# A change to a kernel

A Trainium2 kernel in raw Bass for eight cores. Each change is traced through the code before it is run; then its result is given, and at the end why.

## The inputs

From the reference program:

~~~python
D_MODEL = 1024
BATCH = 1
SEQ = 128
DEPTH = 1
DEC_BATCH = 1
DEC_SEQ = 1024
PAST_LEN = 128
GRID_W = 64
N_ATT_HEADS = 8
ATT_HEAD_DIM = 64
ATT_WIDTH = N_ATT_HEADS * ATT_HEAD_DIM
WIN_ROWS = 8
WIN_COLS = 16
N_ML_HEADS = 4
ML_HEAD_DIM = 128
ML_WIDTH = N_ML_HEADS * ML_HEAD_DIM
MIX_WIDTH = ATT_WIDTH + ML_WIDTH
N_GATES = 4 * N_ML_HEADS
PROJ_WIDTH = 3 * ATT_WIDTH + 4 * ML_WIDTH + N_GATES
ML_CHUNK = 64
D_FF = 2816
CONV_WIDTH = 3
ROPE_THETA = 10000.0
Q_BLOCK = 128
EPS = 1e-6
kernel_name = 'hybrid_natten_mlstm_prefix_dit_step'
_drawn_inputs = setup_inputs
def setup_inputs(seed: int = 0) -> dict:
    key = jax.random.key(seed)
    ks = jax.random.split(key, 26)
    f32 = jnp.float32
    def nrm(k, shape, s=1.0):
        return jax.random.normal(k, shape, f32) * s
    L = DEPTH
    i_bias = nrm(ks[0], (L, 2, 1, N_ML_HEADS), 0.1)
    f_bias = jnp.linspace(3.0, 6.0, N_ML_HEADS, dtype=f32) + nrm(ks[1], (L, 2, 1, N_ML_HEADS), 0.1)
    b_gate = jnp.concatenate([i_bias, f_bias], axis=2).reshape(L, N_GATES)
    return {
        'x_prompt': nrm(ks[2], (BATCH, SEQ, D_MODEL)),
        'x_sample': nrm(ks[3], (DEC_BATCH, DEC_SEQ, D_MODEL)),
        'cache_k': nrm(ks[4], (DEC_BATCH, L, PAST_LEN, N_ATT_HEADS, ATT_HEAD_DIM)),
        'cache_v': nrm(ks[5], (DEC_BATCH, L, PAST_LEN, N_ATT_HEADS, ATT_HEAD_DIM)),
        'state_C': nrm(ks[6], (DEC_BATCH, L, 2, N_ML_HEADS, ML_HEAD_DIM, ML_HEAD_DIM), 0.1),
        'state_n': nrm(ks[7], (DEC_BATCH, L, 2, N_ML_HEADS, ML_HEAD_DIM), 0.1),
        'state_m': nrm(ks[8], (DEC_BATCH, L, 2, N_ML_HEADS), 0.5),
        'c': nrm(ks[9], (DEC_BATCH, D_MODEL)),
        'c_ctx': nrm(ks[10], (D_MODEL,)),
        'w_mod': nrm(ks[11], (L, D_MODEL, 6 * D_MODEL), 0.5 * D_MODEL ** -0.5),
        'b_mod': nrm(ks[12], (L, 6 * D_MODEL), 0.02),
        'norm1_g': 1.0 + nrm(ks[13], (L, D_MODEL), 0.02),
        'norm2_g': 1.0 + nrm(ks[14], (L, D_MODEL), 0.02),
        'w_in': nrm(ks[15], (L, D_MODEL, PROJ_WIDTH), D_MODEL ** -0.5),
        'b_gate': b_gate,
        'q_norm_g': 1.0 + nrm(ks[16], (L, ATT_HEAD_DIM), 0.02),
        'k_norm_g': 1.0 + nrm(ks[17], (L, ATT_HEAD_DIM), 0.02),
        'rpb': nrm(ks[18], (L, N_ATT_HEADS, 2 * WIN_ROWS - 1, 2 * WIN_COLS - 1), 0.1),
        'ml_norm_g': 1.0 + nrm(ks[19], (L, ML_WIDTH), 0.02),
        'w_out': nrm(ks[20], (L, MIX_WIDTH, D_MODEL), MIX_WIDTH ** -0.5),
        'w_up': nrm(ks[21], (L, D_MODEL, 2 * D_FF), D_MODEL ** -0.5),
        'conv_w': nrm(ks[22], (L, CONV_WIDTH, 2 * D_FF), CONV_WIDTH ** -0.5),
        'conv_b': nrm(ks[23], (L, 2 * D_FF), 0.02),
        'w_down': nrm(ks[24], (L, D_FF, D_MODEL), D_FF ** -0.5),
    }
def setup_inputs(seed=0):
    import zlib
    import numpy as np
    out = dict(_drawn_inputs(seed))
    spreads = {}
    factors = {'cache_k': 4.542,
     'cache_v': 3.4,
     'state_C': 8.0,
     'state_n': 8.0,
     'state_m': 8.0,
     'norm2_g': 8.0,
     'q_norm_g': 8.0,
     'k_norm_g': 8.203,
     'rpb': 49.611,
     'ml_norm_g': 25.117,
     'conv_b': 8.0}
    for name, (base, spread) in spreads.items():
        noise = np.random.default_rng([zlib.crc32(name.encode()), seed]).standard_normal(out[name].shape)
        drawn = base * np.exp(spread * noise) if base else spread * noise
        out[name] = __import__('jax').numpy.asarray(drawn.astype(out[name].dtype))
    for name, factor in factors.items():
        out[name] = (out[name] * factor).astype(out[name].dtype)
    return out
~~~

## The kernel

This version passes the check below. Parts that the changes do not touch are left out, as marked.

~~~python
from contextlib import ExitStack
import concourse.bass as bass
from concourse import mybir
F32 = mybir.dt.float32
F32R = mybir.dt.float32r
ALU = mybir.AluOpType
ACT = mybir.ActivationFunctionType
AX = mybir.AxisListType
CORES = 8
P = 128
D = 1024
KT = D // P
# ... lines 13 to 17 left out
AH, AD = 8, 64
# ... lines 19 to 27 left out
BLK = 512
# ... lines 29 to 31 left out
OWN = STEP + 2
NEAR = 5 * P
TOK = 8 * P
TT = TOK // P
NT = NEAR // P
FAR = TOK - NEAR
CTX_AT = OWN - CTX
QT = OWN // 2
KEYS = NEAR + P
AT = KEYS // P
# ... lines 42 to 54 stand in the diff
    def mod(*blocks):
        out.extend(("m", b, k) for k in range(KT) for b in blocks)
    def weights(n):
        out.extend(("w", at[0] + i) for i in range(n))
# ... lines 59 to 75 stand in the diff
    return out
STREAM = stream_order()
PLACE = {e: n for n, e in enumerate(STREAM)}
SPLITS = sum(1 for e in STREAM if e[0] == "w")
IN_AT = [GATE_N + IN_N * n for n in range(7)]
OUT_AT = GATE_N + 7 * IN_N
# ... lines 82 to 106 stand in the diff
def mod_turn(b):
    return (MOD_ON_TENSOR if b in MOD_ON_TENSOR else MOD_ON_VECTOR).index(b)
# ... lines 109 to 112 left out
class Links:
    def __init__(self, eng, sem):
        self.eng, self.sem, self.k = eng, sem, 0
    def wait(self, ins):
        ins.then_inc(self.sem, 1)
        self.k += 1
        self.eng.wait_ge(self.sem, self.k)
class Weights:
    def __init__(self, nc, ctx, io):
# ... lines 122 to 128 stand in the diff
        self.late_hi, self.late_lo = sem("late_hi"), sem("late_lo")
        self.released = sem("released")
        self.more = ExitStack()
        self.loaded = 0
    def early(self, nc, ctx):
        self.hi = ctx.enter_context(nc.sbuf_tensor("high_slices", [P, S, BLK], F32R))
        self.lo = ctx.enter_context(nc.sbuf_tensor("low_slices", [P, S, BLK], F32R))
# ... lines 136 to 138 left out
    def grow(self, nc, ctx):
        self.raw_more = ctx.enter_context(nc.sbuf_tensor("more_raw_slices", [P, R_END - R, BLK], F32))
# ... lines 141 to 147 stand in the diff
        (hi, lo), at = (self.late_parts[0], at) if at < S_MIX else (self.late_parts[1], at - S_MIX)
        return hi[:, at:at + 2, :], lo[:, at:at + 2, :]
    def parts(self, i, cols=slice(0, BLK)):
        if i < OUT_AT:
            return self.hi[:, i % S, cols], self.lo[:, i % S, cols]
        hi, lo = self.late_pair(late_turn(i))
        return hi[:, i % 2, cols], lo[:, i % 2, cols]
    def load(self, sp, until):
        while 2 * self.loaded < min(until, len(STREAM)):
            q = self.loaded
            before = PAIR_BEFORE[q]
            for e in [] if before is None else STREAM[2 * before:2 * before + 2]:
                if e[0] == "w" and whole(e[1]):
                    sp.wait_ge(self.released, e[1] + 1)
                elif e[0] == "w":
                    self.wait_low(sp, e[1])
                elif e[1] in MOD_ON_TENSOR:
                    sp.wait_ge(self.mod_taken, mod_turn(e[1]) * KT + e[2] + 1)
                else:
                    sp.wait_ge(self.mod_used, mod_turn(e[1]) * KT + e[2] + 1)
            sp.dma_start(self.raw_at(2 * q, 2), self.io["stream"][:, 2 * q:2 * q + 2, :]).then_inc(self.raw_in[PAIR_SLOT[q]], 16)
            self.loaded += 1
# ... lines 170 to 179 left out
    def act(self, act, slices):
        for i in slices:
            raw = self.wait_raw(act, ("w", i))
            if i >= S:
                act.wait_ge(self.released, i - S + 1)
            act.activation(self.parts(i)[0], raw, ACT.Copy).then_inc(self.hi_act, 1)
    def low(self, eng, i):
        eng.wait_ge(self.hi_act, i + 1)
        hi, lo = self.parts(i)
        return eng.tensor_tensor(lo, self.raw_at(PLACE["w", i]), hi.bitcast(F32), ALU.subtract)
    def dve(self, dve, slices):
        for i in slices:
            if not early_on_pool(i):
                self.low(dve, i).then_inc(self.lo_dve, 1)
    def pool(self, pool, slices):
        for i in slices:
            if early_on_pool(i):
                self.low(pool, i).then_inc(self.lo_pool, 1)
# ... lines 198 to 215 left out
    mm = pe.matmul(out, a[0], b, start=first, stop=last)
# ... lines 217 to 221 left out
def block_of(k):
    return range(IN_AT[k], IN_AT[k] + IN_N)
COLS = {}
for _name, _n in (("c", KT), ("b_mod", 6 * KT), ("gains", 2 * KT), ("b_gate", 1), ("qk_gain", 2), ("ml_gain", MH), ("m_init", 1),
                  ("flag", 1), ("edge", 1), ("conv_w", 3 * 2 * FT), ("conv_b", 2 * FT)):
    COLS[_name] = slice(sum(s.stop - s.start for s in COLS.values()), sum(s.stop - s.start for s in COLS.values()) + _n)
# ... lines 228 to 232 left out
def project(nc, io, keep, w, right):
    with ExitStack() as ctx, ExitStack() as far:
        def sb(name, shape, dt=F32):
            return ctx.enter_context(nc.sbuf_tensor(name, shape, dt))
        def ps(name, n):
            return ctx.enter_context(nc.psum_tensor(name, [P, n], F32))
        def sem(name):
            return ctx.enter_context(nc.semaphore(name))
        cols, mats, modc = keep["cols"], keep["mats"], keep["mod"]
        w.early(nc, ctx)
        space = right.enter_context(nc.sbuf_tensor("tokens", [P, TT * (MW + MH * HD)], F32, side="right"))
        xT = space[:, 0:KT * TOK].rearrange("p (k n) -> p k n", k=KT)
        keep["k_ml"] = k_ml = space[:, 0:TT * MW].rearrange("p (t n) -> p t n", t=TT)
        keep["v_ml"] = v_ml = space[:, TT * MW:].rearrange("p (t h n) -> p t h n", t=TT, h=MH)
        h_far = far.enter_context(nc.sbuf_tensor("pj_h_far", [P, KT, 2, FAR], F32R, side="right"))
# ... lines 248 to 258 stand in the diff
        ak_norm = [scratch[:, 4 * HP * OWN + j * AW:4 * HP * OWN + (j + 1) * AW] for j in range(2)]
        ak_sq = scratch[:, 4 * HP * OWN + 2 * AW:4 * HP * OWN + 3 * AW]
        lf, li, run, row_tmp = (scratch[0:RW, j * TOK:(j + 1) * TOK] for j in range(4))
        gain = sb("pj_gain", [P, KT])
        csilu = keep["csilu"]
        acc = [sb(f"pj_mod_acc{j}", [P, BLK]) for j in range(2)]
# ... lines 265 to 276 stand in the diff
        unit = [ps(f"pj_unit{j}", BLK) for j in range(3)]
# ... lines 278 to 289 stand in the diff
        scaled = sem("pj_scaled")
        h_hi = sem("pj_h_hi")
        far_shifted = sem("pj_far_shifted")
        h_lo_near = sem("pj_h_lo_near")
        h_lo_far = sem("pj_h_lo_far")
# ... lines 295 to 303 left out
        kv_done = sem("pj_kv_done")
# ... lines 305 to 327 left out
        KV_BANKS = 5
        ones, ident = keep["ones"], mats[:, MATS["ident"]]
        def near_or_far(k, t):
            if t < NT:
                return [h_near[:, k, part, t * P:(t + 1) * P] for part in range(2)]
# ... lines 333 to 351 stand in the diff
            for t in range(NT):
                pool.wait_ge(ak_summed, t + 1)
                link.wait(pool.tensor_scalar(ak_sum[:, t, :], ak_sum[:, t, :], 1.0 / AD, EPS, ALU.mult, ALU.add))
                pool.tensor_tensor(ak_sum[:, t, :], ak_sum[:, t, :], half[:, :], ALU.pow).then_inc(ak_rstd, 1)
            pool.wait_ge(context_in, 32)
        def wait_kv(eng, b, t):
            if t == TT - 1:
                eng.wait_ge(w.released, IN_AT[b] + KT)
            else:
# ... lines 361 to 369 stand in the diff
            a = [rows[:, 0:BLK], rows[:, BLK:], unit[0][:, :], spare[:, :]] if b == MO else [two[:, 0:BLK], two[:, BLK:], unit[1][:, :], unit[2][:, :]]
# ... lines 371 to 382 left out
        def _(pe):
            def mod_slices(b, ks):
                for k in ks:
                    raw = w.wait_raw(pe, ("m", b, k))
                    pe.matmul(mod_row_bank(b), csilu[:, k:k + 1], raw, start=(k == 0), stop=(k == KT - 1)).then_inc(w.mod_taken, 1)
            def mod_columns(*blocks):
                if blocks[0]:
                    pe.wait_ge(mod_read, blocks[0])
                if blocks[-1] in MOD_ON_TENSOR:
                    pe.wait_ge(mod_row, mod_turn(blocks[-1]) + 1)
                for b in blocks:
                    if b not in MOD_ON_TENSOR:
                        pe.wait_ge(w.mod_used, (mod_turn(b) + 1) * KT)
# ... lines 396 to 410 stand in the diff
            mod_columns(0, 1)
            def gate_product(out, tokens, k, h, first, last):
# ... lines 413 to 429 stand in the diff
                        w.wait_low(pe, IN_AT[b] + k)
                    mm = three(pe, bank, near_or_far(k, t), w.parts(IN_AT[b] + k), k == 0, k == KT - 1)
                    if last:
                        mm.then_inc(w.released, 1)
                return mm
# ... lines 435 to 455 left out
            def ak_turn(t):
# ... lines 457 to 459 left out
                for hp in range(HP):
# ... lines 461 to 482 stand in the diff
                pe.wait_ge(own_rows, 1)
                for t in range(1, TT):
                    pe.transpose(rows[:, (t - 1) * RW:t * RW], run[:, t * P:(t + 1) * P], ident[0:RW, 0:RW])
                for t in range(2):
# ... lines 487 to 503 stand in the diff
            pe.wait_ge(own_sum, 8)
# ... lines 505 to 509 left out
            for t in range(NT):
# ... lines 511 to 514 left out
                if t == 0:
                    for at, bank in rms_cuts():
                        mm = pe.matmul(bank, mats[:, MATS["swap"]], keep["q_ml"][:, :, :].rearrange("p h n -> p (h n)")[:, at], start=True, stop=True)
# ... lines 518 to 525 stand in the diff
                wait_bank(NT + t)
                mm = token_tile(AV, t, token_bank(NT + t), t == NT - 1)
                if t < NT - 1:
# ... lines 529 to 534 stand in the diff
            act.dma_start(cols[:, :], io["cols"]).then_inc(cols_in, 16)
# ... lines 536 to 568 stand in the diff
                wait_kv(act, MV, t)
                act.wait_ge(ones_set, 2)
                act.activation(v_ml[:, t, :, 0:MD], kv_bank(n).rearrange("p (h n) -> p h n", h=MH), ACT.Copy).then_inc(kv_read, 1)
# ... lines 572 to 580 left out
            link.wait(act.activation(row_tmp, row_tmp, ACT.Exp, scale=-1.0))
# ... lines 582 to 600 stand in the diff
            take_k(TT - 1)
# ... lines 602 to 647 left out
        def _(dve):
            link = Links(dve, vec_link)
            dve.memset(keep["eps"][:, :], EPS)
            dve.memset(half[:, :], -0.5)
# ... lines 652 to 658 stand in the diff
                to = acc[turn % 2][:, :]
                if turn >= 2 and ks[0] == 0:
                    dve.wait_ge(cols_done, MOD_ON_VECTOR[turn - 2] + 1)
                for k in ks:
                    raw = w.wait_raw(dve, ("m", b, k))
                    if k == 0:
                        dve.tensor_scalar(to, raw, csilu[:, 0:1], None, ALU.mult).then_inc(w.mod_used, 1)
                    else:
                        dve.wait_ge(w.mod_used, turn * KT + k)
                        dve.scalar_tensor_tensor(out=to, in0=raw, scalar=csilu[:, k:k + 1], in1=to, op0=ALU.mult, op1=ALU.add).then_inc(w.mod_used, 1)
            for j in range(KT // 2):
# ... lines 670 to 672 left out
                dve.tensor_tensor(sq_sum[j % 2], sq[0], sq[1], ALU.add).then_inc(added, 1)
            def mod_take(*blocks):
                dve.wait_ge(cols_done, blocks[-1] + 1)
# ... lines 676 to 736 stand in the diff
            dve.memset(run[:, 0:OWN], 0.0)
            link.wait(dve.tensor_reduce(tiny[:, 0:1], li[:, OWN:], AX.X, ALU.max))
            link.wait(dve.tensor_tensor(tiny[:, 2:3], tiny[:, 0:1], tiny[:, 1:2], ALU.max))
# ... lines 740 to 749 left out
            link.wait(dve.tensor_tensor(res[:, 2, :], res[:, 2, :], res[:, 1, :], ALU.add))
            dve.tensor_copy(nat[0:RB, :, 0:OWN], res[0:RB, :, :])
            dve.tensor_copy(nat[RB:RW, :, 0:OWN], res[RB:RW, :, ::-1]).then_inc(own_rows, 1)
            dve.wait_ge(own_exp, 5)
# ... lines 754 to 760 stand in the diff
                    dve.wait_ge(k_rope, t)
                x = k_raw[t % 2].rearrange("p (h g a f) -> p h g a f", h=MH, g=2, a=2)
                y = k_ml[:, t, :].rearrange("p (h g a f) -> p h g a f", h=MH, g=2, a=2)
                z = k_tmp.rearrange("p (h g a f) -> p h g a f", h=MH, g=2, a=2)
                c = cos[:, t:t + 1, :, :].to_broadcast([P, MH, 2, 32])
                s = sin[:, t:t + 1, :, :].to_broadcast([P, MH, 2, 32])
                for a in range(2):
                    dve.tensor_tensor(y[:, :, :, a, :], x[:, :, :, a, :], c, ALU.mult)
                    op = dve.tensor_tensor(z[:, :, :, a, :], x[:, :, :, 1 - a, :], s, ALU.mult)
                link.wait(op)
                for a in range(2):
                    op = dve.tensor_tensor(y[:, :, :, a, :], y[:, :, :, a, :], z[:, :, :, a, :], ALU.add if a else ALU.subtract)
                op.then_inc(k_rope, 1)
            rope(0)
            rope(1)
# ... lines 776 to 795 stand in the diff
                    dve.tensor_tensor(to(c), to(c), bank[:, OWN:2 * OWN], ALU.add).then_inc(own_sum, 1)
# ... lines 797 to 820 left out
            link.wait(dve.tensor_tensor(q[:, :, :], q[:, :, :], angles("cos_q", MH), ALU.mult))
            dve.tensor_tensor(flat, flat, q_tmp, ALU.add)
# ... lines 823 to 831 stand in the diff
            for b in range(2):
                at = slice(AD * b, AD * b + AD)
                dve.scalar_tensor_tensor(out=keep["qT"][at, b, :, :].rearrange("p h n -> p (h n)"), in0=q_raw[at], scalar=q_gain[at, 0:1],
# ... lines 835 to 844 stand in the diff
        def sb(name, shape, dt=F32):
            return ctx.enter_context(nc.sbuf_tensor(name, shape, dt))
        def sem(name):
            return ctx.enter_context(nc.semaphore(name))
        cols, mats, ones, pick = keep["cols"], keep["mats"], keep["ones"], keep["pick"]
        ident = mats[:, MATS["ident"]]
        k_ml, v_ml, q_ml, kT, v_at, qT, rows, w_cols = (keep[n] for n in ("k_ml", "v_ml", "q_ml", "kT", "v_at", "qT", "rows", "w_cols"))
# ... lines 852 to 866 left out
        bias = [sb(f"mx_bias{j}", [P, KEYS]) for j in range(3)]
        prob = [sb(f"mx_prob{j}", [P, KEYS]) for j in range(3)]
        probT = [kw[j][:, 0:AT, 0:QT] for j in range(2)]
        acc = keep["mod_acc"] = [keep[name][:, :, :].rearrange("p h n -> p (h n)")[:, 0:BLK] for name in ("q_ml", "o_gate")]
# ... lines 871 to 1066 left out
            def weights(n):
                act.wait_ge(dm_done, n + 1)
                act.activation(dm[n % 2][:, :, :], dm[n % 2][:, :, :], ACT.Exp).then_inc(w_done, 1)
# ... lines 1070 to 1219 left out
        def sb(name, shape, dt=F32):
            return ctx.enter_context(nc.sbuf_tensor(name, shape, dt))
        def sem(name):
            return ctx.enter_context(nc.semaphore(name))
        w.grow(nc, ctx)
        cols, modc, mixed = keep["cols"], keep["mod"], keep["mix"]
        xo = sb("fi_x", [P, KT, OWN])
        x1 = sb("fi_x1", [P, KT, OWN])
        sq = xn = y = sb("fi_y", [P, KT, OWN])
        rstd = sb("fi_rstd", [P, OWN])
        gain = sb("fi_gain", [P, KT])
# ... lines 1231 to 1241 left out
        x_in = sem("fi_x_in")
        x1_done = sem("fi_x1_done")
        squared = sem("fi_squared")
# ... lines 1245 to 1247 left out
        rstd_done = sem("fi_rstd_done")
# ... lines 1249 to 1432 left out
            dve.scalar_tensor_tensor(out=gain[:, :], in0=modc[:, SC2 * KT:(SC2 + 1) * KT], scalar=1.0, in1=cols[:, COLS["gains"]][:, KT:2 * KT],
                                     op0=ALU.add, op1=ALU.mult)
# ... lines 1435 to 1509 left out
    lo, hi = LAT, 0
# ... lines 1511 to 1514 left out
        lo, hi = min(lo, rs * GRID_W + cs), max(hi, (rs + WIN_ROWS - 1) * GRID_W + cs + WIN_COLS)
    lo, hi = min(lo, a), max(hi, e)
# ... lines 1517 to 1520 left out
    before, after = np.arange(a - 1, -1, -1), np.arange(e, LAT)
# ... lines 1522 to 1526 left out
    mask_i, mask_f = np.zeros((RW, TOK), f), np.zeros((RW, TOK), f)
    cos, sin = np.ones((TOK, 2, 32), f), np.zeros((TOK, 2, 32), f)
    at = np.arange(TOK)
    if core < LATENT_CORES:
        tokens = token_lists(core)
# ... lines 1532 to 1538 left out
        own = (at >= CTX_AT) & (at < OWN)
# ... lines 1540 to 1548 left out
    pairs = np.kron(np.eye(2, dtype=f), np.ones((AD, AD), f))
    mats = np.concatenate([eye, eye[partner], pairs, own_t(cos).reshape(P, OWN), (own_t(sin) * sign).reshape(P, OWN)], axis=1)
    pick = np.zeros((RW, 2 * MH, P), f)
# ... lines 1552 to 1555 left out
    return {"mask_i": mask_i, "mask_f": mask_f, "cos": tile(cos), "sin": tile(sin), "mats": mats, "pick": pick,
            "causal": causal.reshape(2, 2, P, OWN).transpose(2, 0, 1, 3)}
# ... lines 1558 to 1563 left out
        tokens = token_lists(core)
# ... lines 1565 to 1568 left out
        at = np.nonzero((kr >= rs) & (kr < rs + WIN_ROWS) & (kc >= cs) & (kc < cs + WIN_COLS))
# ... lines 1570 to 1581 left out
    part = lambda n: w_mod[:, n * D:(n + 1) * D]
    order = (1, 0, 2, 4, 3, 5)
    mod = [slices(part(n)) for n in order]
    b_mod = [by_partition(a["b_mod"][0, n * D:(n + 1) * D]) for n in order]
    mod = np.concatenate([m[half * KT:(half + 1) * KT] for half in range(2) for m in mod[:2]] + mod[2:])
# ... lines 1587 to 1589 left out
    for place, first in ((0, 0), (RB, 2 * MH), (64, MH), (64 + RB, 3 * MH)):
        gate_cols[:, place:place + MH] = w_in[:, 7 * BLK + first:7 * BLK + first + MH]
        b_gate[place:place + MH, 0] = a["b_gate"][0, first:first + MH]
    gates = gate_cols.reshape(GATE_N, KT // GATE_N, P, P).transpose(0, 2, 1, 3).reshape(GATE_N, P, BLK)
# ... lines 1594 to 1597 left out
    weights = np.concatenate([gates] + [slices(col(n)) for n in (mv, mk, mq, mo, aq, ak, av)] + [slices(w_out), slices(up), slices(a["w_down"][0])])
# ... lines 1599 to 1601 left out
    gains = np.concatenate([by_partition(a["norm1_g"][0]), by_partition(a["norm2_g"][0])], axis=1)
# ... lines 1603 to 1619 left out
        xT = np.ascontiguousarray(x.T.reshape(KT, P, TOK).transpose(1, 0, 2))
        cols = np.concatenate([by_partition(a["c"][0] if latent else a["c_ctx"]), b_mod, gains, b_gate, qk, by_partition(a["ml_norm_g"][0]),
                               m_init if latent else np.zeros((P, 1), f), np.full((P, 1), 1 if latent else 0, f),
                               np.full((P, 1), 1 if latent else 0, f), conv_w, by_partition(a["conv_b"][0])], axis=1)
# ... lines 1624 to 1630 left out
        keep = {}
# ... lines 1632 to 1663 left out
    io = {name[3:]: nc.dram_tensor(name, a.shape, _mybir.dt.from_np(a.dtype), kind="ExternalInput").ap() for name, a in maps[0].items()}
    for name, shape in OUTS.items():
        io[name] = nc.dram_tensor(f"out_{name}", shape, _mybir.dt.float32, kind="ExternalOutput").ap()
# ... lines 1667 to 1669 left out
    last = LATENT_CORES - 1
# ... lines 1671 to 1677 left out
~~~

## The check

Each version is built for the chip and then run in the instruction-level simulator with its race detector on. The run must end, and the outputs must be finite and agree with the reference within bounds. A version can fail by a data race, a semaphore race, a deadlock, NaN or inf, wrong values, a read of memory that it has not written, or a refusal by the build. The simulator fills memory that was never written with NaN and refuses most reads of bytes that still belong to an earlier tile. The race detector takes semaphore waits and drains, with what follows from them, as order. Queue order serves between TensorE's matmuls and transposes, except in the row-tile case below; on another engine it does not order a compute instruction's write after an earlier compute instruction's read, whatever the distance. It also counts as data races, when nothing orders them, two engines on one PSUM bank and 32-partition quadrant, reads included; two matmuls from different row tiles of one tiling mode into one bank and quadrant; and two Pool instructions in which different Q7 cores both read or both write the same 16 partitions, the cores being counted from each operand's start partition. A wait on an engine's compute instruction covers its earlier compute instructions. Most reads of SBUF or PSUM bytes last written under another tensor's name are refused, padding included.

## Change 1, to the kernel above

~~~diff
--- before.py
+++ after.py
@@ -42,13 +42,14 @@
 RW = 36
 RB = 32
 DIRS = ((0, 0), (1, RB))
+FAR_RING = 4
 SC1, SH1, G1, SC2, SH2, G2 = range(6)
 MOD_BLOCKS = 6 * D // BLK
 GATE_N, IN_N, UP_BLOCKS, DOWN_N = 2, KT, 2 * FF // BLK, FT
 MV, MK, MQ, MO, AQ, AK, AV = range(7)
-MOD_ON_TENSOR = (1, 3)
-S, S_MIX, S_END = 9, 10, 14
-R, R_END = 12, 26
+MOD_ON_TENSOR = (1,)
+S, S_MIX, S_END = 10, 10, 14
+R, R_END, R_START = 12, 26, 12
 WHOLE = (KT - 2, KT - 1)
 def stream_order():
     out, at = [], [0]
@@ -59,17 +60,18 @@
         at[0] += n
     mod(0, 1)
     weights(GATE_N + IN_N // 2)
-    mod(2, 3)
+    mod(2)
     weights(IN_N // 2)
+    mod(3)
     mod(4)
     mod(5)
     weights(IN_N)
     mod(6)
     mod(7)
+    weights(4 * IN_N)
     mod(8)
-    weights(4 * IN_N)
+    weights(IN_N)
     mod(9)
-    weights(IN_N)
     mod(10)
     mod(11)
     weights(2 * KT + UP_BLOCKS * KT + 2 * DOWN_N)
@@ -82,25 +84,25 @@
 UP_AT = OUT_AT + 2 * KT
 OUT_ORDER = [*range(HP, KT), *range(HP)]
 DOWN_AT = UP_AT + UP_BLOCKS * KT
-def pair_slots(pairs, grow):
-    slot, before, fresh, oldest, made = [], [], [], [], 0
+def pair_slots(pairs, rings):
+    slot, before, last = [], [], {}
     for q in range(pairs):
-        for at, n in grow:
-            if q == at:
-                fresh.extend(range(made, n))
-                made = n
-        before.append(None if fresh else oldest.pop(0))
-        slot.append(fresh.pop(0) if fresh else slot[before[q]])
-        oldest.append(q)
+        ring = next(ring for at, ring in reversed(rings) if q >= at)
+        slot.append(min(ring, key=lambda n: last.get(n, n - len(ring) - pairs)))
+        before.append(last.get(slot[q]))
+        last[slot[q]] = q
     return slot, before
 def whole(i):
     return UP_AT <= i < DOWN_AT and (i - UP_AT) % KT in WHOLE
 LATE_PAIRS = [i for i in range(OUT_AT, SPLITS, 2) if not whole(i)]
 def late_turn(i):
     return LATE_PAIRS.index(i - i % 2)
+RAW_START = PLACE["m", 4, 0] // 2
 RAW_END = (PLACE["w", OUT_AT + S_MIX] + R) // 2
-PAIR_SLOT, PAIR_BEFORE = pair_slots((len(STREAM) + 1) // 2, ((0, R // 2), (RAW_END, R_END // 2)))
-LATE_SLOT, LATE_BEFORE = pair_slots(len(LATE_PAIRS), ((0, S_MIX // 2), (S_MIX // 2, S_END // 2)))
+RAW_PLACES = range(R // 2)
+START_PLACES = range(R_END // 2, (R_END + R_START) // 2)
+PAIR_SLOT, PAIR_BEFORE = pair_slots((len(STREAM) + 1) // 2, ((0, [*START_PLACES, *RAW_PLACES]), (RAW_START, RAW_PLACES), (RAW_END, range(R_END // 2))))
+LATE_SLOT, LATE_BEFORE = pair_slots(len(LATE_PAIRS), ((0, range(S_MIX // 2)), (S_MIX // 2, range(S_END // 2))))
 def mod_at(part, k):
     return k // 4 * 2 * 4 + part * 4 + k % 4 if part in (SC1, SH1) else part * KT + k
 MOD_ON_VECTOR = [b for b in range(MOD_BLOCKS) if b not in MOD_ON_TENSOR]
@@ -122,7 +124,7 @@
         self.io = io
         self.raw = ctx.enter_context(nc.sbuf_tensor("raw_slices", [P, R, BLK], F32))
         sem = lambda name: ctx.enter_context(nc.semaphore(name))
-        self.raw_in = [sem(f"raw_in{j}") for j in range(R_END // 2)]
+        self.raw_in = [sem(f"raw_in{j}") for j in range((R_END + R_START) // 2)]
         self.mod_used, self.mod_taken = sem("mod_used"), sem("mod_taken")
         self.hi_act = sem("hi_act")
         self.lo_dve, self.lo_pool = sem("lo_dve"), sem("lo_pool")
@@ -141,7 +143,11 @@
         self.late_parts.append([ctx.enter_context(nc.sbuf_tensor(name, [P, S_END - S_MIX, BLK], F32R)) for name in ("more_high_slices", "more_low_slices")])
     def raw_at(self, place, n=1):
         at = 2 * PAIR_SLOT[place // 2] + place % 2
-        ring, at = (self.raw, at) if at < R else (self.raw_more, at - R)
+        if at >= R_END:
+            half = R_START // 2
+            ring, at = self.raw_start[(at - R_END) // half], (at - R_END) % half
+        else:
+            ring, at = (self.raw, at) if at < R else (self.raw_more, at - R)
         return ring[:, at:at + n, :] if n > 1 else ring[:, at, :]
     def late_pair(self, q):
         at = 2 * LATE_SLOT[q]
@@ -248,11 +254,14 @@
         far.close()
         keep["kT"] = kT = right.enter_context(nc.sbuf_tensor("keysT", [P, HP, KEYS], F32, side="right"))
         keep["v_at"] = v_at = right.enter_context(nc.sbuf_tensor("values", [P, AT, AW], F32, side="right"))
+        w.raw_start = [x.rearrange("p (n m) -> p n m", m=BLK) for x in (kT[:, :, :].rearrange("p h n -> p (h n)"), v_at[:, :, :].rearrange("p t n -> p (t n)"))]
         h_near = sb("pj_h_near", [P, KT, 2, NEAR], F32R)
         scratch = sb("pj_scratch", [P, 4096])
-        sq = [scratch[:, j * TOK:(j + 1) * TOK] for j in range(2)]
-        rstd = scratch[:, 2 * TOK:3 * TOK]
-        sq_sum = [scratch[:, 3 * TOK:4 * TOK], rstd]
+        sq = [scratch[:, j * NEAR:(j + 1) * NEAR] for j in range(2)]
+        sq_sum = [scratch[:, (2 + j) * NEAR:(3 + j) * NEAR] for j in range(2)]
+        rstd = scratch[:, 4 * NEAR:4 * NEAR + TOK]
+        far_sq = [scratch[:, j * FAR:(j + 1) * FAR] for j in range(FAR_RING)]
+        far_sum = scratch[:, FAR_RING * FAR:(FAR_RING + 1) * FAR]
         k_raw = [scratch[:, j * BLK:(j + 1) * BLK] for j in range(2)]
         k_tmp = scratch[:, 2 * BLK:3 * BLK]
         q_raw, q_tmp, rms_sq, rms_r = (scratch[:, j * HP * OWN:(j + 1) * HP * OWN] for j in range(4))
@@ -265,12 +274,12 @@
         q_gain = sb("pj_q_gain", [P, 1])
         cos = sb("pj_cos", [P, TT, 2, 32])
         sin = sb("pj_sin", [P, TT, 2, 32])
-        mod_rows = [x[0:1, :, :, :].rearrange("p t g f -> p (t g f)") for x in (cos, sin)]
+        mod_row_at = cos[0:1, :, :, :].rearrange("p t g f -> p (t g f)")
         half = sb("pj_half", [P, AH])
         ak_sum = sb("pj_ak_sum", [P, NT, AH])
-        own = sb("pj_own_scan", [RW, 2, OWN])
+        own = keep["q_ml"][0:RW, 0:2, :]
         res = sb("pj_own_result", [RW, 3, OWN])
-        nat = sb("pj_own_rows", [RW, 3, 2 * P])
+        nat = keep["qT"][0:RW, :, :, :].rearrange("p a h n -> p (a h n)")[:, 0:6 * P].rearrange("p (a n) -> p a n", a=3)
         tiny = sb("pj_tiny", [RW, 8])
         two = ps("pj_two", 2 * BLK)
         rows = ps("pj_rows", 2 * BLK)
@@ -278,12 +287,21 @@
         spare = ps("pj_spare", BLK)
         cols_in = sem("pj_cols_in")
         small_in = sem("pj_small_in")
-        x_in = [sem(f"pj_x_in{j}") for j in range(4)]
+        near_in = [sem(f"pj_near_in{j}") for j in range(4)]
+        far_in = [sem(f"pj_far_in{j}") for j in range(4)]
         silu_c = sem("pj_silu_c")
         squared = sem("pj_squared")
         added = sem("pj_added")
         summed = sem("pj_summed")
         rstd_done = sem("pj_rstd_done")
+        far_squared = sem("pj_far_squared")
+        far_added = sem("pj_far_added")
+        far_summed = sem("pj_far_summed")
+        far_rstd = sem("pj_far_rstd")
+        far_scaled = sem("pj_far_scaled")
+        far_hi = sem("pj_far_hi")
+        gained = sem("pj_gained")
+        h_set = sem("pj_h_set")
         mod_row = sem("pj_mod_row")
         cols_done = sem("pj_cols_done")
         mod_read = sem("pj_mod_read")
@@ -333,19 +351,18 @@
             return [h_far[:, k, part, t * P - NEAR:(t + 1) * P - NEAR] for part in range(2)]
         @block.sync
         def _(sp):
+            def load_x(j, tokens, done):
+                sp.dma_start(xT[:, 2 * j:2 * j + 2, tokens], io["xT"][:, 2 * j:2 * j + 2, tokens]).then_inc(done[j], 16)
             for j in range(4):
-                sp.dma_start(xT[:, 2 * j:2 * j + 2, :], io["xT"][:, 2 * j:2 * j + 2, :]).then_inc(x_in[j], 16)
+                load_x(j, slice(0, NEAR), near_in)
+            w.load(sp, PLACE["m", 4, 0])
+            for j in range(4):
+                load_x(j, slice(NEAR, TOK), far_in)
             w.load(sp, PLACE["m", 10, 0] + R)
         @block.gpsimd
         def _(pool):
             link = Links(pool, pool_link)
-            def low_far(k):
-                pool.wait_ge(far_shifted, k + 1)
-                pool.tensor_tensor(h_far[:, k, 1, :], xT[:, k, NEAR:], h_far[:, k, 0, :].bitcast(F32), ALU.subtract).then_inc(h_lo_far, 1)
-            w.pool(pool, range(6))
-            for k in range(KT):
-                low_far(k)
-                w.pool(pool, {5: [7], 7: [9]}.get(k, []))
+            w.pool(pool, range(GATE_N + KT))
             pool.wait_ge(w.released, IN_AT[MK] + KT)
             pool.dma_start(kT[:, :, NEAR:], io["cache_kT"]).then_inc(context_in, 16)
             pool.dma_start(v_at[:, NT, :], io["cache_v"]).then_inc(context_in, 16)
@@ -361,9 +378,9 @@
                 eng.wait_ge(kv_done, (TT - 1) * (b - MV) + t + 1)
         def mod_out(blocks):
             at = slice(4 * blocks[0], 4 * blocks[-1] + 4)
-            return (spare if blocks[0] < 9 else two)[:, at], at
+            return (spare if blocks[0] < 8 else two)[:, at], at
         def mod_row_bank(b):
-            return (unit[0], spare)[mod_turn(b)][0:1, :]
+            return unit[0][0:1, :]
         def kv_bank(n):
             return (unit[0][:, :], unit[1][:, :], unit[2][:, :], two[:, 0:BLK], two[:, BLK:])[n % KV_BANKS]
         def own_banks(b):
@@ -396,15 +413,14 @@
                     row = b in MOD_ON_TENSOR
                     for j in range(4):
                         at = slice(j * P, (j + 1) * P)
-                        part = mod_rows[mod_turn(b)][:, at] if row else acc[mod_turn(b) % 2][:, at]
+                        part = mod_row_at[:, at] if row else acc[mod_turn(b) % 2][:, at]
                         mm = pe.matmul(mod_out((b,))[0][:, j:j + 1], part, ones[0:1 if row else P, 0:1], start=True, stop=True)
                     mm.then_inc(cols_done, 1)
             pe.wait_ge(ones_set, 1)
             pe.wait_ge(silu_c, 1)
             for j in range(KT // 2):
                 pe.wait_ge(added, j + 1)
-                for c in range(2):
-                    at = slice(c * BLK, (c + 1) * BLK)
+                for at in (slice(0, BLK), slice(BLK, NEAR)):
                     mm = pe.matmul(two[:, at], ones[:, :], sq_sum[j % 2][:, at], start=(j == 0), stop=(j == KT // 2 - 1))
                 mm.then_inc(summed, 1)
             mod_slices(1, range(KT))
@@ -413,17 +429,23 @@
                 i = k // 4
                 at = slice(k % 4 * P, k % 4 * P + P)
                 return three(pe, out, w.parts(i, at), (h[:, k, 0, tokens], h[:, k, 1, tokens]), first, last)
-            def gates(ks):
+            def gates_near(ks):
                 for k in ks:
                     if k % 4 == 0:
                         w.wait_low(pe, k // 4)
                     pe.wait_ge(h_lo_near, k + 1)
                     gate_product(rows[:, 0:BLK], slice(0, BLK), k, h_near, k == 0, k == KT - 1)
                     gate_product(rows[:, BLK:NEAR], slice(BLK, NEAR), k, h_near, k == 0, False)
+            def gates_far():
+                for k in range(KT):
                     pe.wait_ge(h_lo_far, k + 1)
                     mm = gate_product(rows[:, NEAR:TOK], slice(0, FAR), k, h_far, False, k == KT - 1)
                     if k % 4 == 3:
                         mm.then_inc(w.released, 1)
+            def sum_far():
+                pe.wait_ge(far_added, KT - 1)
+                pe.wait_ge(mod_read, 4)
+                pe.matmul(spare[:, P:P + FAR], ones[:, :], far_sum, start=True, stop=True).then_inc(far_summed, 1)
             def token_tile(b, t, bank, last, ks=range(KT)):
                 for k in ks:
                     if t == 0:
@@ -461,22 +483,24 @@
                     mm = pe.transpose(unit[1 + t % 2][:, hp * P:(hp + 1) * P], ak_norm[t % 2][:, hp * P:(hp + 1) * P], ident)
                 mm.then_inc(ak_turned, 1)
             first, rest = range(KT // 2), range(KT // 2, KT)
-            pe.wait_ge(mod_read, 2)
-            mod_slices(3, range(3))
             for k in first:
-                gates([k])
-                for t in range(3):
+                pe.wait_ge(h_lo_near, k + 1)
+                for t in range(KV_BANKS):
                     token_tile(MV, t, kv_bank(t), False, [k])
-                if k == 0:
-                    mod_slices(3, range(3, 5))
-                if k == 1:
-                    mod_slices(3, range(5, KT))
-                    mod_columns(2, 3)
-            for t in range(3, KV_BANKS):
-                token_tile(MV, t, kv_bank(t), False, first)
-            gates(rest)
-            for t in range(KV_BANKS):
-                token_tile(MV, t, kv_bank(t), False, rest).then_inc(kv_done, 1)
+                if k < 2:
+                    gates_near([k])
+            mod_columns(2, 3)
+            gates_near([2, 3])
+            for k in rest:
+                pe.wait_ge(h_lo_near, k + 1)
+                for t in range(KV_BANKS):
+                    mm = token_tile(MV, t, kv_bank(t), False, [k])
+                    if k == KT - 1:
+                        mm.then_inc(kv_done, 1)
+                if k == KT // 2 + 1:
+                    sum_far()
+                gates_near([k])
+            gates_far()
             kv_block(MV, KV_BANKS)
             def turn_weights():
                 pe.wait_ge(weigh, 1)
@@ -487,17 +511,17 @@
                     mm = pe.transpose(rows[:, (TT - 1 + t) * RW:(TT + t) * RW], nat[:, 0, t * P:(t + 1) * P], ident[0:RW, 0:RW])
                 mm.then_inc(turned, 1)
             def beside_keys(t):
-                for blocks, at in (((4,), 1), ((5,), 2), ((6,), 4), ((7,), 5), ((8,), TT - 1)):
+                for b, at in ((4, 1), (5, 4), (6, 5), (7, TT - 1)):
                     if t == at:
-                        mod_columns(*blocks)
-                if t == 2:
+                        mod_columns(b)
+                if t == 3:
                     turn_weights()
             kv_block(MK, 0, beside_keys)
             pe.wait_ge(kv_read, 2 * TT - 1)
             own_block(MQ)
             pe.wait_ge(kv_read, 2 * TT)
             pe.wait_ge(turned_read, 1)
-            pe.wait_ge(mod_read, 9)
+            pe.wait_ge(mod_read, 8)
             own_block(MO)
             pe.wait_ge(own_sum, 4)
             own_block(AQ)
@@ -518,8 +542,6 @@
                     mm.then_inc(swap_done, 1)
                 if t == 2:
                     rms_sums()
-                if t == 3:
-                    mod_columns(9)
                 if t >= 2:
                     ak_turn(t - 2)
             for t in range(NT):
@@ -529,6 +551,10 @@
                     mm.then_inc(av_done, 1)
                 if t < 2:
                     ak_turn(NT - 2 + t)
+                if t == 1:
+                    mod_columns(8)
+                if t == NT - 1:
+                    mod_columns(9)
         @block.scalar
         def _(act):
             link = Links(act, act_link)
@@ -536,33 +562,56 @@
             act.wait_ge(cols_in, 16)
             act.activation(csilu[:, :], cols[:, COLS["c"]], ACT.Silu).then_inc(silu_c, 1)
             for k in range(KT):
-                act.wait_ge(x_in[k // 2], 16)
+                act.wait_ge(near_in[k // 2], 16)
                 if k >= 2:
                     act.wait_ge(added, k // 2)
-                act.activation(sq[k % 2], xT[:, k, :], ACT.Square).then_inc(squared, 1)
-            def mod_row_out(b):
-                act.wait_ge(w.mod_taken, (mod_turn(b) + 1) * KT)
-                act.activation(mod_rows[mod_turn(b)], mod_row_bank(b), ACT.Copy).then_inc(mod_row, 1)
+                act.activation(sq[k % 2], xT[:, k, 0:NEAR], ACT.Square).then_inc(squared, 1)
             act.wait_ge(summed, KT // 2)
-            link.wait(act.activation(rstd, two[:, :], ACT.Ln, scale=1.0 / D, bias=keep["eps"][:, 0:1]))
-            act.activation(rstd, rstd, ACT.Exp, scale=-0.5).then_inc(rstd_done, 1)
-            mod_row_out(1)
-            w.act(act, range(6))
-            def high_h(k):
+            link.wait(act.activation(rstd[:, 0:NEAR], two[:, 0:NEAR], ACT.Ln, scale=1.0 / D, bias=keep["eps"][:, 0:1]))
+            act.activation(rstd[:, 0:NEAR], rstd[:, 0:NEAR], ACT.Exp, scale=-0.5).then_inc(rstd_done, 1)
+            act.wait_ge(w.mod_taken, KT)
+            act.activation(mod_row_at, mod_row_bank(1), ACT.Copy).then_inc(mod_row, 1)
+            def set_h(k, tokens, hi, hi_done, done):
+                at = dict(scale=gain[:, k:k + 1], bias=modc[:, mod_at(SH1, k):mod_at(SH1, k) + 1])
+                act.activation(hi[:, k, 0, :], xT[:, k, tokens], ACT.Identity, **at).then_inc(hi_done, 1)
+                act.wait_ge(hi_done, k + 1)
+                act.activation(xT[:, k, tokens], xT[:, k, tokens], ACT.Identity, **at).then_inc(done, 1)
+            def near(k):
                 act.wait_ge(scaled, k + 1)
-                shift = modc[:, mod_at(SH1, k):mod_at(SH1, k) + 1]
-                act.activation(h_near[:, k, 0, :], xT[:, k, 0:NEAR], ACT.Identity, bias=shift).then_inc(h_hi, 1)
-                far = xT[:, k, NEAR:]
-                act.activation(h_far[:, k, 0, :], far, ACT.Identity, bias=shift).then_inc(h_hi, 1)
-                act.wait_ge(h_hi, 2 * k + 2)
-                act.activation(far, far, ACT.Identity, bias=shift).then_inc(far_shifted, 1)
-            for k in range(KT // 2):
-                high_h(k)
-            mod_row_out(3)
-            for k in range(KT // 2, KT):
-                high_h(k)
-                w.act(act, [k + 2])
-            for to, name in ((li, "mask_i"), (lf, "mask_f"), (mats[:, :], "mats"), (cos[:, :, :, :], "cos"), (sin[:, :, :, :], "sin"), (keep["pick"][:, :, :], "pick")):
+                act.wait_ge(gained, k // (KT // 2) + 1)
+                set_h(k, slice(0, NEAR), h_near, h_hi, h_set)
+            def square_far(k):
+                act.wait_ge(far_in[k // 2], 16)
+                if k >= FAR_RING:
+                    act.wait_ge(far_added, max(k - FAR_RING, 1))
+                act.activation(far_sq[k % FAR_RING], xT[:, k, NEAR:], ACT.Square).then_inc(far_squared, 1)
+            w.act(act, range(3))
+            near(0)
+            w.act(act, range(3, 5))
+            near(1)
+            w.act(act, [5])
+            near(2)
+            near(3)
+            for to, name in ((mats[:, :], "mats"), (cos[:, :, :, :], "cos"), (sin[:, :, :, :], "sin"), (keep["pick"][:, :, :], "pick")):
+                act.dma_start(to, io[name]).then_inc(small_in, 16)
+            w.act(act, range(GATE_N + KT // 2, GATE_N + KT))
+            for k in range(FAR_RING):
+                square_far(k)
+            near(4)
+            near(5)
+            square_far(4)
+            square_far(5)
+            near(6)
+            square_far(6)
+            square_far(7)
+            near(7)
+            act.wait_ge(far_summed, 1)
+            link.wait(act.activation(rstd[:, NEAR:], spare[:, P:P + FAR], ACT.Ln, scale=1.0 / D, bias=keep["eps"][:, 0:1]))
+            act.activation(rstd[:, NEAR:], rstd[:, NEAR:], ACT.Exp, scale=-0.5).then_inc(far_rstd, 1)
+            for k in range(KT):
+                act.wait_ge(far_scaled, k + 1)
+                set_h(k, slice(NEAR, TOK), h_far, far_hi, far_shifted)
+            for to, name in ((li, "mask_i"), (lf, "mask_f")):
                 act.dma_start(to, io[name]).then_inc(small_in, 16)
             def take_v(t):
                 n = t
@@ -582,19 +631,18 @@
             act.activation(row_tmp, row_tmp, ACT.Ln, bias=1.0).then_inc(soft_out, 1)
             take_v(2)
             take_v(3)
+            for t in range(4, TT - 1):
+                take_v(t)
+            w.act(act, block_of(MK))
+            take_v(TT - 1)
             act.wait_ge(state_m, 1)
             act.activation(run[:, OWN:], li[:, OWN:], ACT.Exp, bias=tiny[:, 3:4]).then_inc(weigh, 1)
             for j in range(2):
                 act.activation(keep["rows"][:, 3 * OWN + j:3 * OWN + j + 1], tiny[:, 1:2], ACT.Exp, bias=tiny[:, 3:4]).then_inc(own_exp, 1)
-            take_v(4)
             act.wait_ge(own_rows, 1)
             act.activation(keep["rows"][:, 0:OWN], nat[:, 1, 0:OWN], ACT.Copy, scale=-1.0).then_inc(own_exp, 1)
             act.activation(keep["rows"][:, OWN:2 * OWN], nat[:, 1, 0:OWN], ACT.Exp, scale=-1.0, bias=tiny[:, 4:5]).then_inc(own_exp, 1)
             act.activation(keep["rows"][:, 2 * OWN:3 * OWN], nat[:, 2, 0:OWN], ACT.Exp, scale=-1.0).then_inc(own_exp, 1)
-            for t in range(5, TT - 1):
-                take_v(t)
-            w.act(act, block_of(MK))
-            take_v(TT - 1)
             for t in range(TT - 1):
                 take_k(t)
             w.act(act, block_of(MQ))
@@ -652,7 +700,6 @@
             dve.memset(ones[:, :], 1.0).then_inc(ones_set, 1)
             dve.memset(nat[:, :, :], 0.0)
             dve.memset(keep["qT"][AD:P, 0, :, :], 0.0)
-            dve.memset(keep["qT"][0:AD, 1, :, :], 0.0)
             dve.wait_ge(silu_c, 1)
             def mod_block(b, ks=range(KT)):
                 turn = mod_turn(b)
@@ -676,61 +723,79 @@
                 bank, at = mod_out(blocks)
                 dve.tensor_tensor(modc[:, at], bank, cols[:, COLS["b_mod"]][:, at], ALU.add).then_inc(mod_read, len(blocks))
             def scale(k):
-                dve.scalar_tensor_tensor(out=xT[:, k, :], in0=xT[:, k, :], scalar=gain[:, k:k + 1], in1=rstd, op0=ALU.mult, op1=ALU.mult)\
-                   .then_inc(scaled, 1)
-            def low_h(k):
-                dve.wait_ge(h_hi, 2 * k + 1)
-                shift = modc[:, mod_at(SH1, k):mod_at(SH1, k) + 1]
-                dve.scalar_tensor_tensor(out=h_near[:, k, 1, :], in0=xT[:, k, 0:NEAR], scalar=shift, in1=h_near[:, k, 0, :].bitcast(F32),
-                                         op0=ALU.add, op1=ALU.subtract).then_inc(h_lo_near, 1)
+                dve.tensor_tensor(xT[:, k, 0:NEAR], xT[:, k, 0:NEAR], rstd[:, 0:NEAR], ALU.mult).then_inc(scaled, 1)
+            def scale_far(k):
+                dve.tensor_tensor(xT[:, k, NEAR:], xT[:, k, NEAR:], rstd[:, NEAR:], ALU.mult).then_inc(far_scaled, 1)
+            def low_near(k):
+                dve.wait_ge(h_set, k + 1)
+                dve.tensor_tensor(h_near[:, k, 1, :], xT[:, k, 0:NEAR], h_near[:, k, 0, :].bitcast(F32), ALU.subtract).then_inc(h_lo_near, 1)
+            def low_far(k):
+                dve.wait_ge(far_shifted, k + 1)
+                dve.tensor_tensor(h_far[:, k, 1, :], xT[:, k, NEAR:], h_far[:, k, 0, :].bitcast(F32), ALU.subtract).then_inc(h_lo_far, 1)
+            def add_far(ks):
+                for k in ks:
+                    dve.wait_ge(far_squared, k + 1)
+                    if k > 1:
+                        dve.wait_ge(far_added, k - 1)
+                    dve.tensor_tensor(far_sum, far_sum if k > 1 else far_sq[0], far_sq[k % FAR_RING], ALU.add).then_inc(far_added, 1)
             def gain_of(part):
                 mod_take(2 * part, 2 * part + 1)
                 dve.wait_ge(mod_read, 2 * part + 2)
                 at = slice(part * KT // 2, (part + 1) * KT // 2)
                 sc1 = mod_at(SC1, at.start)
-                link.wait(dve.scalar_tensor_tensor(out=gain[:, at], in0=modc[:, sc1:sc1 + KT // 2], scalar=1.0, in1=cols[:, COLS["gains"]][:, at],
-                                                   op0=ALU.add, op1=ALU.mult))
-            mod_block(0)
-            w.dve(dve, range(4))
+                dve.scalar_tensor_tensor(out=gain[:, at], in0=modc[:, sc1:sc1 + KT // 2], scalar=1.0, in1=cols[:, COLS["gains"]][:, at],
+                                         op0=ALU.add, op1=ALU.mult).then_inc(gained, 1)
+            mod_block(0, range(3))
+            dve.wait_ge(rstd_done, 1)
+            for k in range(3, KT):
+                scale(k - 3)
+                mod_block(0, [k])
+            for k in range(KT - 3, KT):
+                scale(k)
+            w.dve(dve, range(3))
             gain_of(0)
-            dve.wait_ge(rstd_done, 1)
-            scale(0)
-            scale(1)
-            low_h(0)
-            w.dve(dve, range(4, 6))
+            low_near(0)
+            w.dve(dve, range(3, 6))
             mod_block(2, range(1))
-            scale(2)
-            low_h(1)
+            low_near(1)
             mod_block(2, range(1, 3))
-            scale(3)
-            low_h(2)
+            low_near(2)
             mod_block(2, range(3, 5))
-            low_h(3)
+            low_near(3)
             mod_block(2, range(5, KT))
+            w.dve(dve, range(GATE_N + KT // 2, GATE_N + KT))
+            mod_block(3)
             gain_of(1)
-            for k in range(KT // 2, KT):
-                scale(k)
-                if k > KT // 2:
-                    low_h(k - 1)
-                    w.dve(dve, [k + 1])
-            low_h(KT - 1)
-            w.dve(dve, range(KT + 1, GATE_N + KT))
+            low_near(4)
+            add_far(range(1, 4))
+            low_near(5)
+            add_far(range(4, 6))
+            low_near(6)
+            add_far(range(6, KT))
+            low_near(7)
+            mod_block(4, range(4))
+            dve.wait_ge(far_rstd, 1)
+            scale_far(0)
+            for k in range(1, KT):
+                scale_far(k)
+                low_far(k - 1)
+            low_far(KT - 1)
             dve.wait_ge(h_lo_near, KT)
-            dve.wait_ge(h_hi, 2 * KT)
             dve.wait_ge(h_lo_far, KT)
             dve.memset(v_ml[:, :, :, MD:HD], 1.0).then_inc(ones_set, 1)
-            mod_block(4)
-            mod_block(5)
+            mod_block(4, range(4, KT))
             dve.wait_ge(small_in, SMALL)
             dve.wait_ge(w.released, GATE_N)
             bias = cols[:, COLS["b_gate"]]
             dve.scalar_tensor_tensor(out=li[:, :], in0=rows[0:RW, :], scalar=bias[0:RW], in1=li[:, :], op0=ALU.add, op1=ALU.add)
             link.wait(dve.tensor_scalar(run[:, :], rows[64:64 + RW, :], bias[64:64 + RW], None, ALU.add))
             dve.scalar_tensor_tensor(out=row_tmp, in0=run[:, :], scalar=-1.0, in1=run[:, :], op0=ALU.mult, op1=ALU.max).then_inc(soft_in, 1)
+            mod_block(5, range(4))
             dve.wait_ge(soft_out, 1)
             link.wait(dve.scalar_tensor_tensor(out=run[:, :], in0=run[:, :], scalar=0.0, in1=row_tmp, op0=ALU.min, op1=ALU.subtract))
             link.wait(dve.tensor_tensor(lf[:, :], run[:, :], lf[:, :], ALU.mult))
             link.wait(dve.tensor_tensor_scan(run[:, OWN:], lf[:, OWN:], lf[:, OWN:], 0.0, ALU.add, ALU.min))
+            w.dve(dve, block_of(MK))
             dve.tensor_tensor(tiny[:, 1:2], run[:, TOK - 1:TOK], cols[0:RW, COLS["m_init"]], ALU.add)
             link.wait(dve.tensor_tensor(li[:, OWN:], li[:, OWN:], lf[:, OWN:], ALU.subtract))
             link.wait(dve.tensor_tensor(li[:, OWN:], li[:, OWN:], run[:, OWN:], ALU.add))
@@ -754,7 +819,7 @@
             inter = keep["rows"][:, OWN:2 * OWN]
             dve.tensor_scalar(inter, inter, cols[0:RW, COLS["flag"]], None, ALU.mult)
             dve.tensor_copy(keep["m_out"][:, :], tiny[:, 2:3])
-            w.dve(dve, block_of(MK))
+            mod_block(5, range(4, KT))
             def rope(t):
                 dve.wait_ge(kv_read, TT + t + 1)
                 if t:
@@ -776,20 +841,19 @@
             mod_take(4)
             mod_block(6)
             rope(2)
-            mod_take(5)
+            rope(3)
             dve.wait_ge(turned, 1)
             dve.tensor_copy(keep["w_cols"][:, :, :], rows[:, 0:(TT + 1) * RW].rearrange("p (t r) -> p t r", r=RW)).then_inc(turned_read, 1)
+            dve.memset(keep["qT"][0:AD, 1, :, :], 0.0)
+            mod_take(5)
             mod_block(7)
-            rope(3)
             rope(4)
+            rope(5)
             mod_take(6)
-            mod_block(8)
-            rope(5)
-            mod_take(7)
             rope(6)
             w.dve(dve, block_of(MQ))
             rope(7)
-            mod_take(8)
+            mod_take(7)
             def add_own(b, to):
                 for c, bank in enumerate(own_banks(b)):
                     dve.wait_ge(own_read, (MQ, MO, AQ).index(b) * 4 + c + 1)
@@ -823,9 +887,10 @@
             dve.wait_ge(own_sum, 12)
             dve.tensor_tensor(rms_sq, q_raw, q_raw, ALU.mult).then_inc(rms_in, 1)
             scale_ak(0)
+            mod_block(8, range(4))
             sum_ak(1)
             scale_ak(1)
-            mod_block(9)
+            mod_block(8, range(4, KT))
             sum_ak(2)
             scale_ak(2)
             dve.wait_ge(rms_rstd, 1)
@@ -835,10 +900,12 @@
                                          in1=rms_r[at], op0=ALU.mult, op1=ALU.mult)
             sum_ak(3)
             scale_ak(3)
-            mod_take(9)
             w.dve(dve, block_of(AV))
             sum_ak(4)
             scale_ak(4)
+            mod_block(9)
+            mod_take(8)
+            mod_take(9)
 UNITS = AH * 2
 def mix(nc, io, keep, w):
     with ExitStack() as ctx:
~~~

### Trace

1. The hunks in order.
 - Constants: `FAR_RING`, `MOD_ON_TENSOR = (1,)`, S 9 to 10, `R_START = 12`.
 - Stream order: blocks 3 and 8 move.
 - `pair_slots` takes rings; `raw_in` grows to 19 semaphores; `raw_at` reaches `raw_start`, views of `kT` and `v_at`.
 - Scratch is re-cut; `own` moves into `q_ml`, `nat` into `qT`; semaphores are added.
 - x is loaded as near and far; far low parts move from Pool to DVE.
 - `mod_out` splits at 8; the far sum goes to `spare[:, P:P+FAR]`.
 - PE, ACT and DVE sequences are reordered; modulation takes move later.

2. Stream numbers. m0 and m1 interleave in pairs 0-7, w0-5 are pairs 8-10, m2 11-14, w6-9 15-16, m3 17-20, m4 21-24, m5 25-28, MK 29-32. `RAW_START` is 21. For fresh places the key is n-12-pairs, so places 0-5 come first, then 13-18. Pairs 0-5 take 0-5, pairs 6-11 take 13-18, pairs 12-17 return to 0-5, and pairs 18-20 take 13-15. From pair 21 only 0-5 are used, pair 21 after pair 12. Place 18 is slice 36: (36-26)//6 = 1, offset 4, in `v_at`. Each view holds six slices: `v_at` is 6 x 512, and `kT` is HP x 768, 3072 for the four head pairs. The indices fit.

3. Is `raw_start` safe against `h_far`? `far.close()` precedes `kT`, so `kT` and `v_at` lie over `h_far` (8 x 2 x 384 = 6144 words, the same size). Places 13-18 hold m0/m1 k6-7, w0-5, m2 k0-1 and m3 k2-7. ACT writes `h_far` after `far_scaled`, which DVE raises after `mod_block(3)` and its lows; that covers DVE's reads. PE's reads of m1 are covered by ACT's `wait_ge(w.mod_taken, KT)`. Pool's lows of w0-5 are covered because PE passed `wait_low` for w0-w7 before `sum_far`, and ACT waits `far_summed`. w8 and w9, not yet waited for there, sit in place 4, outside the overlap. DVE's own write of the low half waits `far_shifted`, behind `far_scaled`. The bytes are read under the name that wrote them last. This closes.

4. Do the loads stall? Pair 20 waits for lows of w0 and w1, then the far x loads follow on SP. ACT reaches w0-9 without far x, and w0-9 need no release since S is 10. Pair 32 needs pair 26, m5 k2-3; DVE does `mod_block(5, range(4))` before `w.dve(dve, block_of(MK))`, so exactly the needed pairs are consumed. Pair 33 needs m5 k4-5, which follow. MQ pairs 41-44 need pairs 35-38, consumed by `mod_block(6)` and `mod_block(7)` before MQ's lows. No cycle.

5. Scratch. `sq` is 0-1280, `sq_sum` 1280-2560, `rstd` 2560-3584; `far_sq` 0-1536 and `far_sum` 1536-1920. ACT's first far square follows `summed` at 4, so PE and DVE are done with the old contents. Ring of four: square 4 needs add 1 (`far_added` 1), square 5 also add 1, square 6 waits 2, square 7 waits 3; each matches the add that read the slot. Adds k = 1 to 7 raise `far_added` to 7, the value PE awaits. The `li` and `lf` DMAs are issued after the far ACT loop, behind `far_summed`. `run` overlaps `rstd`, and its write waits `w.released` at 2, behind all `far_scaled`. Ordered.

6. `set_h`: the high part reads xT, `wait_ge(hi_done, k + 1)` precedes the in-place write, and DVE's subtract waits `h_set` or `far_shifted`. Scale and bias are per-partition pointers, which the Trainium skill's ScalarE page allows. `near(k)` waits `gained` k//4+1, covering `modc` and `gain`; the far part follows `near(7)`. The value is still x·rstd·gain+shift. The removed `h_hi` wait before the `v_ml` memset is replaced by `h_lo_far` reaching KT, which follows every ACT read.

7. PSUM. Is `spare` shared unsafely? `sum_far` waits `mod_read` 4, so DVE's reads of blocks 2 and 3 are over. ACT's Ln reads it before `far_rstd`; PE's next write there, column 4 in MK, comes after `gates_far`, which waits `h_lo_far`. The matmul fills 128-511, one bank. The first five MV tiles use `two` and `unit`; `two` was read by ACT before `rstd_done`, and `unit[0]` before `mod_row`. In `rows`, the near start at k = 0 clears the bank's bits, so the first far product overwrites and later ones add, as the PSUM page states of the written bits.

8. Columns and turns. `mod_turn` is 0 for block 0, then 1 to 8 for blocks 2 to 9. `mod_block(3)` waits `cols_done` 1, block 4 waits 3, block 5 waits 4; each frees the accumulator of that parity. In MK, column 5 at t = 4 waits `mod_read` 5 (`mod_take(4)` after `rope(1)`); column 6 at t = 5 waits 6, from `mod_take(5)` after `rope(3)` and `turned`, which PE raises at t = 3; column 7 at t = 7 waits 7, from `mod_take(6)` after `rope(5)`. All need only earlier tiles. At AV, column 9 waits `mod_read` 9, raised by `mod_take(8)` after `mod_block(9)`; `mod_take(9)` follows. No cycle. The bank choice of `token_bank` and `rms_cuts` is left out.

9. ACT's reorder: `w.act(act, block_of(MK))` waits at most release 8, reached at MV tile 7, which needs `kv_read` 3. DVE's MK lows come before the scan that raises `state_m` and `own_rows`; ACT has by then passed the MK highs and take_v(7). PE's turn at t = 3 waits only for `own_rows` and for `weigh`, which ACT raises behind its wait for `state_m`. No cycle.

10. `nat` in `qT`: the memset covers all 768 words under `qT`. Readers are ACT (DVE waits `own_exp` 5) and PE (DVE waits `turned`), both before the moved memset of `qT[0:AD, 1]`; the later q write fills the a = 0 half. `own` in `q_ml` ends before `own_rows`, ahead of the MQ copies. `mod_row_at` in `cos` is read by PE before `gained`, and ACT issues the `cos` DMA after `near(3)`. Space: two new slices add 4096 bytes, against 3072 from `nat` and 8 x OWN from `own`. OWN exceeds 128, since two 128-row transposes serve it, so at least 4104 bytes return.

11. The riskiest new access is the use of `kT` and `v_at` as raw slices under `h_far`; `far_scaled`, `mod_taken` and `far_summed` close it together. Left-out lines, such as the banks at AV and the accumulators of blocks 10 and 11, whose turn parity changes, remain a residual doubt. No printed line shows a fault, so a pass is forecast.

Verdict before the run: it passes the check (chance of passing: 75 in 100).

### Result

The version passed the check. It also gave the right result on a Trainium2 chip.

## Why change 1 passed

A near version deadlocked:

~~~text
DeadlockException: Deadlock detected!
simulate(): machine quiescent with 13 timeline(s) still parked — deadlock:
  Core 0: ACT waits for PE, PE waits for DVE, DVE waits for ACT.
  Core 0: ACT is stuck at I-1505 (Activation, kernel.py:191): released (Sem126) is 0 and must be >= 1. PE I-562 (Matmult, kernel.py:227) would add 1, but comes 102 instructions after I-448, where PE is stuck; 205 more instructions would add to it.
  Core 0: PE is stuck at I-448 (EventSemaphore, just before kernel.py:225): pj_h_lo_near (Sem156) is 4 and must be >= 5. DVE I-1969 (TensorTensor, kernel.py:732) would add 1, but DVE is stuck at it; 3 more instructions would add to it.
[cut]
~~~

From that version to this one:

~~~diff
--- before.py
+++ after.py
@@ -49,5 +49,5 @@
 MV, MK, MQ, MO, AQ, AK, AV = range(7)
 MOD_ON_TENSOR = (1,)
-S, S_MIX, S_END = 9, 10, 14
+S, S_MIX, S_END = 10, 10, 14
 R, R_END, R_START = 12, 26, 12
 WHOLE = (KT - 2, KT - 1)
@@ -278,7 +278,7 @@
         half = sb("pj_half", [P, AH])
         ak_sum = sb("pj_ak_sum", [P, NT, AH])
-        own = sb("pj_own_scan", [RW, 2, OWN])
+        own = keep["q_ml"][0:RW, 0:2, :]
         res = sb("pj_own_result", [RW, 3, OWN])
-        nat = sb("pj_own_rows", [RW, 3, 2 * P])
+        nat = keep["qT"][0:RW, :, :, :].rearrange("p a h n -> p (a h n)")[:, 0:6 * P].rearrange("p (a n) -> p a n", a=3)
         tiny = sb("pj_tiny", [RW, 8])
         two = ps("pj_two", 2 * BLK)
@@ -701,5 +701,4 @@
             dve.memset(nat[:, :, :], 0.0)
             dve.memset(keep["qT"][AD:P, 0, :, :], 0.0)
-            dve.memset(keep["qT"][0:AD, 1, :, :], 0.0)
             dve.wait_ge(silu_c, 1)
             def mod_block(b, ks=range(KT)):
@@ -846,4 +845,5 @@
             dve.wait_ge(turned, 1)
             dve.tensor_copy(keep["w_cols"][:, :, :], rows[:, 0:(TT + 1) * RW].rearrange("p (t r) -> p t r", r=RW)).then_inc(turned_read, 1)
+            dve.memset(keep["qT"][0:AD, 1, :, :], 0.0)
             mod_take(5)
             mod_block(7)
~~~

The riskiest place is ACT's run of high slices placed ahead of `near(4)`. In `Weights.act`, `if i >= S` demands `act.wait_ge(w.released, i - S + 1)` in effect. `w.act(act, range(GATE_N + KT // 2, GATE_N + KT))` covers slices 6 to 9. The first release comes in `gates_far()`, after `gates_near` has waited for `h_lo_near` up to 8, and those lows need ACT's `near(4)` to `near(7)`.

With `S, S_MIX, S_END = 10, 10, 14`, slice 9 needs no release: slices 0 to 9 fill a ring of ten. Slice 10, the first of MK, waits for release 1, and ACT reaches it after `take_v` of tiles 4 to 6.

The near version has S = 9, so slice 9 waits for release 1. The message says just that: ACT stuck at an Activation with `released` 0, needing 1; PE stuck with `pj_h_lo_near` 4, needing 5; DVE stuck at the TensorTensor that would add it. DVE's semaphore is in the cut part, but the message says that DVE waits for ACT, and the one wait in `low_near(4)` is for `h_set` 5, which ACT's `near(4)` gives.

The rule comes from the code and the message: a ring slot's release must not depend on work that the same engine issues after the wait.

The trace in hindsight. Step 4 decided it: "w0-9 need no release since S is 10", the very line whose old value deadlocked the near version.

False, step 1: "blocks 3 and 8 move"; block 9 moves too, behind one more `weights(IN_N)`.
False, step 9: "ACT has by then passed the MK highs and take_v(7)"; DVE's lows wait on `hi_act`, which covers ACT only through the MK highs, and no printed wait orders `take_v(TT - 1)` before DVE's raise.
False, step 9: "the scan that raises `state_m` and `own_rows`"; a `tensor_copy` raises `own_rows`, and the printed `tensor_tensor_scan` stands before the MK lows. The lows do come before that raise.
Too wide, step 2: "From pair 21 only 0-5 are used" holds only up to pair `RAW_END`, from which the ring is `range(R_END // 2)`.

Step 9's kv bank wait and the raising of `state_m`, step 10's OWN above 128 and the end of `own`, and step 8's bank choice rested on left-out lines or inference. The passing run settles for this check the doubts over AV banks and the accumulators of blocks 10 and 11. The chip run gave the right result.

To carry over. When a change reorders an engine's ring fills ahead of other work, compute for the last fill before that work which release it needs, and check that the releasing instruction does not wait on the work placed after the fill.
